# A change to a kernel

A Trainium2 kernel in Tile for eight cores. Each change is traced through the code before it is run; then its result is given, and at the end why.

## The inputs

From the reference program:

~~~python
D_MODEL = 1024
BATCH = 1
SEQ = 2048
DEPTH = 1
D_MIX = D_MODEL
D_HYENA = D_MIX // 2
D_POOL = D_MIX - D_HYENA
HYENA_ORDER = 2
SHORT_CONV = 3
FILTER_EMB = 33
FILTER_HIDDEN = 64
FILTER_INNER = 2
DECAY_TARGET = 1e-2
FAST_DECAY_PCT = 0.3
SLOW_DECAY_PCT = 1.5
POOL_WINDOWS = (2, 4, 8, 16)
N_POOL_GROUPS = len(POOL_WINDOWS)
POOL_GROUP = D_POOL // N_POOL_GROUPS
D_HY_STREAMS = (HYENA_ORDER + 1) * D_HYENA
D_IN_PROJ = D_HY_STREAMS + D_HYENA + 2 * D_POOL
DEEPNORM_ALPHA = (2.0 * DEPTH) ** 0.25
DEEPNORM_BETA = (8.0 * DEPTH) ** -0.25
LN_EPS = 1e-5
kernel_name = "hybrid_hyena_pool_adaln_deepnorm_encoder"
_drawn_inputs = setup_float32
def setup_float32(seed: int = 0) -> dict:
    key = jax.random.key(0)
    ks = jax.random.split(key, 21)
    f32 = jnp.float32
    def nrm(k, shape, scale):
        return jax.random.normal(k, shape, f32) * scale
    n = DEPTH
    return {
        "x": nrm(ks[0], (BATCH, SEQ, D_MODEL), 1.0),
        "c": nrm(ks[1], (BATCH, D_MODEL), 1.0),
        "w_ada": nrm(ks[2], (n, D_MODEL, 3 * D_MODEL), 0.5 * D_MODEL ** -0.5),
        "b_ada": nrm(ks[3], (n, 3 * D_MODEL), 0.02),
        "w_in": nrm(ks[4], (n, D_MODEL, D_IN_PROJ), D_MODEL ** -0.5),
        "b_in": nrm(ks[5], (n, D_IN_PROJ), 0.02),
        "conv_w": nrm(ks[6], (n, SHORT_CONV, D_HY_STREAMS), SHORT_CONV ** -0.5),
        "conv_b": nrm(ks[7], (n, D_HY_STREAMS), 0.02),
        "filt_w1": nrm(ks[8], (n, FILTER_EMB, FILTER_HIDDEN), FILTER_EMB ** -0.5),
        "filt_b1": nrm(ks[9], (n, FILTER_HIDDEN), 0.1),
        "filt_w_inner": nrm(ks[10], (n, FILTER_INNER, FILTER_HIDDEN, FILTER_HIDDEN), FILTER_HIDDEN ** -0.5),
        "filt_b_inner": nrm(ks[11], (n, FILTER_INNER, FILTER_HIDDEN), 0.1),
        "filt_w_out": nrm(ks[12], (n, FILTER_HIDDEN, HYENA_ORDER * 2 * D_HYENA),
                          FILTER_HIDDEN ** -0.5 * (SEQ / 8.0) ** -0.5),
        "filt_freq": 1.0 + nrm(ks[13], (n, FILTER_HIDDEN), 0.1),
        "hyena_bias": nrm(ks[14], (n, HYENA_ORDER, D_HYENA), 1.0),
        "pool_w": nrm(ks[15], (n, N_POOL_GROUPS, POOL_GROUP, POOL_GROUP), POOL_GROUP ** -0.5),
        "pool_scale": 1.0 + nrm(ks[16], (n, D_POOL), 0.1),
        "w_out": nrm(ks[17], (n, D_MIX, D_MODEL), D_MIX ** -0.5 * DEEPNORM_BETA),
        "b_out": nrm(ks[18], (n, D_MODEL), 0.02),
        "ln_g": 1.0 + nrm(ks[19], (n, D_MODEL), 0.05),
        "ln_b": nrm(ks[20], (n, D_MODEL), 0.02),
    }
def setup_float32(seed=0):
    import zlib
    import numpy as np
    out = dict(_drawn_inputs(seed))
    spreads = {}
    factors = {'b_in': 3.832, 'pool_scale': 8.0, 'b_out': 8.0, 'ln_b': 2.95}
    for name, (base, spread) in spreads.items():
        noise = np.random.default_rng([zlib.crc32(name.encode()), seed]).standard_normal(out[name].shape)
        drawn = base * np.exp(spread * noise) if base else spread * noise
        out[name] = jnp.asarray(drawn.astype(out[name].dtype))
    for name, factor in factors.items():
        out[name] = (out[name] * factor).astype(out[name].dtype)
    return out
def setup_inputs():
    return {k: jnp.asarray(v).astype(jnp.bfloat16) for k, v in setup_float32(0).items()}
~~~

## The kernel

This version passes the check below. Parts that the changes do not touch are left out, as marked.

~~~python
import math
from contextlib import ExitStack
import ml_dtypes
import numpy as np
import concourse.bass as bass
import concourse.tile as tile
from concourse import mybir
from concourse.libnrt import PhysicalAddress, get_dma_mask_from_physical, logical_to_physical_core_id
BF = mybir.dt.bfloat16
F32 = mybir.dt.float32
ACT = mybir.ActivationFunctionType
ALU = mybir.AluOpType
GROUPS = [list(range(8))]
L = 2048
N = 4096
MAGIC = 12582912.0
TWO_PI_DOWN = 6.283185
# ... lines 18 to 29 left out
    return np.ascontiguousarray(np.asarray(a, dtype=np.float64).astype(np.float32).astype(ml_dtypes.bfloat16))
def _constants():
# ... lines 32 to 37 left out
    zt = z.reshape(8, 2, 2, 64, 33)
    out["z"] = _bf(zt.transpose(0, 4, 1, 3, 2).reshape(8, 33, 256))
    lo, hi = math.log(1e-2) / 1.5, math.log(1e-2) / 0.3
# ... lines 41 to 47 left out
    dec = sign[None] * np.exp(-tt[None] * delta[:, None, None])
    dec = dec.reshape(8, 32, 2, 64, 64).transpose(0, 2, 3, 4, 1)
# ... lines 50 to 73 left out
    c_, s_ = np.cos(phi), np.sin(phi)
    bf = np.zeros((2, 64, 32, 2, 64))
# ... lines 76 to 80 left out
    bi = np.zeros((2, 64, 32, 2, 64))
# ... lines 82 to 88 left out
    for win in WINDOWS:
# ... lines 90 to 92 left out
        def block(ti, to, width):
            src = np.arange(128 * ti, 128 * ti + 128)[:, None]
            dst = to + np.arange(width)[None, :]
# ... lines 96 to 102 left out
_C = _constants()
def kernel(tc, ins, outs):
    nc = tc.nc
    out = outs[0]
    ins = {k: v[tuple(slice(None) for _ in v.shape)] for k, v in ins.items()}
    cst = {k: nc.inline_tensor(v, name="c_" + k) for k, v in _C.items()}
# ... lines 109 to 111 left out
    with ExitStack() as es:
        pool = es.enter_context(tc.sbuf_pool(name="sb", bufs=1))
        pool2 = es.enter_context(tc.sbuf_pool(name="sb2", bufs=2))
        psA = es.enter_context(tc.psum_pool(name="psA", bufs=4))
        psB = es.enter_context(tc.psum_pool(name="psB", bufs=4))
        es.enter_context(tc.manual_schedule(engines={ET.SP, ET.Pool, ET.Activation, ET.PE, ET.DVE}))
        def ps(p=psA, dtype=F32):
            if dtype == BF:
                return p.tile([128, 1024], BF, tag="ps", name="psb")
            return p.tile([128, 512], F32, tag="ps", name="psf")
        def sb(shape, name, dtype=BF, tag=None):
            return pool.tile(shape, dtype, name=name, tag=tag or name)
        PADL = 2
        mats = sb([128, 1024], "mats")
        ID = mats[:, 0:128]
        FA = mats[:, 128:256]
        FU = mats[:, 256:512]
        AI = mats[:, 512:768]
        AI2 = mats[:, 768:1024]
        rows = sb([8, 128], "crows")
        wada = sb([128, 8, 384], "wada", tag="wz")
        xst = [sb([128, 4, 1024], "xst0", tag="bfm"), sb([128, 4, 1024], "xst1", tag="bim")]
        xown = sb([128, 1024], "xown", tag="z1")
        brow = sb([3, 128], "brow")
        zt = sb([33, 256], "zt")
        w1 = sb([33, 64], "w1")
        wi = sb([128, 2, 128], "wi")
        frows = sb([4, 64], "frows")
        wfo = sb([128, 2, 64], "wfo")
        hbias = sb([128, 2, 64], "hbias")
        dec = sb([128, 64, 32], "dec", tag="dR")
        wsb = sb([128, 8, 384], "wsb")
        wsm = sb([128, 8, 384], "wsm", tag="wz")
        wpin = sb([128, 8, 128], "wpin")
        pw = sb([128, 64], "pw")
        vrows = sb([6, 6, 64], "vrows")
        band = sb([128, 640], "band")
        hE = sb([128, 64, 64], "hE", tag="hEkre")
        wv = w_in[0].rearrange("(k p) (s q) -> p k s q", p=128, q=512)
        wfv = ins["filt_w_out"][0].rearrange("p (o r c) -> p o r c", o=2, r=2)
        def xtile(n):
            return xst[n // 4][:, n % 4, :]
        def load_x(n):
            for h in range(2):
                nc.sync.dma_start(out=xtile(n)[:, 512 * h:512 * h + 512], in_=x[0, 128 * n:128 * n + 128, 512 * h:512 * h + 512])
        warm = sb([128, 1], "warm", F32)
        nc.vector.memset(warm[:], 0.0)
        pidg = nc.gpsimd.partition_id()
        nc.gpsimd.memset(wi[:], 0.0)
        nc.gpsimd.memset(vrows[:], 0.0)
        nc.scalar.dma_start(out=rows[:], in_=ins["c"].rearrange("o (k p) -> (o k) p", p=128))
        nc.scalar.dma_start(out=mats[:, 0:128], in_=cst["mats"][:, 0:128])
# ... lines 164 to 169 left out
        pid = nc.sync.partition_id()
# ... lines 171 to 178 left out
        nc.gpsimd.dma_start(out=vrows[1:4, 0:3, :], in_=ins["conv_w"][0].rearrange("j (s q) -> j s q", q=512)[:, :, bass.ds(pidg * 64, 64)])
        nc.gpsimd.dma_start(out=vrows[4:5, 0:3, :], in_=ins["conv_b"].rearrange("o (s q) -> o s q", q=512)[:, :, bass.ds(pidg * 64, 64)])
        nc.gpsimd.dma_start(out=vrows[5:6, 4, :], in_=ins["pool_scale"])
        xg = x[0].rearrange("(h i s b) d -> h i s b d", h=2, i=2, s=8)[1]
        for i in range(2):
            nc.sync.dma_start(out=xown[64 * i:64 * i + 64, :], in_=xg[i, bass.ds(pid, 1), :, :].rearrange("s b d -> (s b) d"))
        for n in range(2):
# ... lines 186 to 195 stand in the diff
        nc.vector.memset(hE[64:128, :, 0:32], 0.0)
        pA = sb([128, 2052], "pA", tag="pA")
        sA = sb([128, 2048], "sA", tag="sA")
        pB = sb([64, 2052], "pB")
        q1A = sb([128, 2048], "q1A", tag="qA")
        q1B = sb([64, 2048], "q1B")
        sB = sb([64, 2048], "sB")
        for t_ in (pA, pB):
            nc.vector.memset(t_[:, 0:PADL], 0.0)
            nc.vector.memset(t_[:, PADL + 2048:PADL + 2050], 0.0)
        drA = nc.dram_tensor("drA", [2, 32, 4096], BF)
        zz = sb([128, 2, 1024], "zz", tag="zz")
# ... lines 208 to 223 stand in the diff
        nc.scalar.activation(out=sc[:], in_=pt[:, 0:8], func=ACT.Silu)
        nc.tensor.transpose(pt[:, 8:11], brow[:], ID[0:3, 0:3])
        bada = sb([128, 3], "bada", F32)
        nc.vector.tensor_copy(bada[:], pt[:, 8:11])
        pm = ps(psB)
        for m in range(3):
# ... lines 230 to 232 left out
        msend = sb([128, 3], "msend", F32)
        nc.vector.tensor_add(msend[:], pm[:, 0:3], bada[:])
        pf = ps(psB)
        for h in range(2):
            nc.tensor.matmul(pf[64 * h:64 * h + 64, 0:4], lhsT=frows[:], rhs=ID[0:4, 0:4], start=True, stop=True)
        fs = sb([128, 1], "fs", F32)
        nc.vector.tensor_scalar(out=fs[:], in0=pf[:, 0:1], scalar1=1.0 / (2 * math.pi), scalar2=None, op0=ALU.mult)
        fb = sb([128, 3], "fb", F32)
        nc.vector.tensor_scalar(out=fb[:], in0=pf[:, 1:4], scalar1=fs[:], scalar2=None, op0=ALU.mult)
# ... lines 242 to 291 stand in the diff
        nc.vector.tensor_scalar(out=sc1[:], in0=mod[:, 8:16], scalar1=1.0, scalar2=None, op0=ALU.add)
        shb = sb([128, 8], "shb")
# ... lines 294 to 301 stand in the diff
            lo = 64 if m == 2 else 0
            pb = ps(psB)
            for k in range(8):
                nc.tensor.matmul(pb[lo:128, 0:1], lhsT=wsb[:, k, 128 * m + lo:128 * m + 128], rhs=shb[:, k:k + 1], start=(k == 0), stop=(k == 7))
            nc.vector.tensor_add(pbias[m][lo:128, :], pb[lo:128, 0:1], vecs[m][lo:128, 0:1])
            if m < 2:
                nc.vector.scalar_tensor_tensor(out=q1b[m][:], in0=pbias[m][:], scalar=vecs[m][:, 2:3], in1=vecs[m][:, 4:5], op0=ALU.mult, op1=ALU.add)
# ... lines 309 to 311 left out
        CUTS = (0, 510, 1022, 1534, 2048)
        def conv_ops(m, np_, p, q1, dst, i):
            v = vecs[m]
            lo, hi = CUTS[i], CUTS[i + 1]
            n = hi - lo
            sl = slice(512 * i, 512 * i + 512)
            ops = []
            if m:
                ops.append(lambda: nc.vector.tensor_scalar(out=q1[0:np_, sl], in0=p[0:np_, PADL + 512 * i:PADL + 512 * i + 512], scalar1=v[0:np_, 2:3],
                                                           scalar2=v[0:np_, 4:5], op0=ALU.mult, op1=ALU.add))
            t_ = {}
            def first():
                t_[0], t_[1] = (pool2.tile([128, 514], BF, name="cq%d" % q) for q in range(2))
                nc.vector.tensor_scalar(out=t_[0][0:np_, 0:n], in0=p[0:np_, PADL + lo - 1:PADL + hi - 1], scalar1=v[0:np_, 1:2], scalar2=None, op0=ALU.mult)
            ops.append(first)
            ops.append(lambda: nc.vector.tensor_scalar(out=t_[1][0:np_, 0:n], in0=p[0:np_, PADL + lo + 1:PADL + hi + 1], scalar1=v[0:np_, 3:4], scalar2=None, op0=ALU.mult))
            ops.append(lambda: nc.vector.tensor_add(t_[0][0:np_, 0:n], q1[0:np_, lo:hi], t_[0][0:np_, 0:n]))
            ops.append(lambda: nc.vector.tensor_add(dst[0:np_, lo:hi], t_[0][0:np_, 0:n], t_[1][0:np_, 0:n]))
            return ops
        def proj_vx(i):
# ... lines 332 to 338 stand in the diff
            if i:
                eng = nc.sync if i == 3 else nc.gpsimd
                lo, hi = (0, 512) if i == 1 else ((512, 1024) if i == 2 else (1024, 2048))
                for h in range(2):
                    eng.dma_start(
                        out=drA[h, lo // 64:hi // 64, :].rearrange("a (c b) -> c a b", b=64),
                        in_=sA[64 * h:64 * h + 64, lo:hi].rearrange("p (a b) -> p a b", b=64))
        kk = sb([128, 64, 64], "kk", tag="kkkim")
        wfog = wfo[:].rearrange("p o (g c) -> p c o g", c=2)
        def taps_mm(bb):
            pk = ps(psB)
            for b8 in range(8):
                b = 8 * bb + b8
                for c2 in range(2):
                    nc.tensor.matmul(pk[64 * c2:64 * c2 + 64, 64 * b8:64 * b8 + 64], lhsT=hE[:, b, :],
                                     rhs=wfog[:, c2, :, :], start=True, stop=True)
            return pk
        def taps_mul(bb, pk):
            nc.vector.tensor_mul(
                kk[:, :, 8 * bb:8 * bb + 8].rearrange("p (o g) b -> p b o g", o=2),
                pk[:].rearrange("p (b o g) -> p b o g", b=8, o=2),
                dec[:, 8 * bb:8 * bb + 8, :].unsqueeze(2).to_broadcast([128, 8, 2, 32]))
            if bb == 0:
                for c2 in range(2):
                    p0 = 64 * c2
                    nc.vector.tensor_add(
                        kk[p0:p0 + 1, :, 0], kk[p0:p0 + 1, :, 0],
                        hbias[p0:p0 + 1, :, :].rearrange("p o (g c) -> p c (o g)", c=2)[:, c2, :])
        gbc = sb([128, 1024], "gbc")
        def gate_rows(h):
            pgb = ps(psB)
            for i in range(4):
# ... lines 371 to 430 stand in the diff
        nc.sync.dma_start(out=wsb[:, :, 320:384], in_=wv[:, :, 5, bass.ds(pid * 64, 64)])
        nc.sync.dma_start(out=wo[:, 0:4, :], in_=ins["w_out"][0, 0:512, :].rearrange("(k p) n -> p k n", p=128))
        nc.sync.dma_start(out=band[:], in_=cst["band"][bass.ds(pid // 2, 1), :, :].rearrange("o p f -> (o p) f"))
        nc.sync.dma_start(out=bob[:], in_=ins["b_out"].to_broadcast([128, 1024]))
        nc.sync.dma_start(out=xres[:], in_=x[0].rearrange("(j s p) d -> s p j d", j=2, s=8)[bass.ds(pid, 1), :, :, :].rearrange("s p j d -> (s p) j d"))
        for t_, nm in ((lng, "ln_g"), (lnb, "ln_b")):
            nc.sync.dma_start(out=t_[:], in_=ins[nm].to_broadcast([128, 1024]))
# ... lines 438 to 476 stand in the diff
        pg2 = sb([128, 2052], "pg2", tag="pA")
        pgT = sb([128, 16, 128], "pgT", tag="sA")
# ... lines 479 to 543 stand in the diff
                def mm(lo, hi, b, off, start, stop):
                    nc.tensor.matmul(pq[:, 64 * (lo - a0):64 * (hi - a0)], lhsT=B_[b], rhs=pgT[:, lo + off:hi + off, 0:64],
                                     start=start, stop=stop, skip_group_check=True)
                if h:
                    mm(a0, a1, 3, -1, True, False)
                    mm(15, 16, 2, 0, False, False)
                    mm(a0, m1, 4, 1, False, False)
                else:
                    mm(a0, a1, 4, 1, True, False)
# ... lines 553 to 560 stand in the diff
                cc.remote_dma_broadcast_einops(recv[:], src[:].rearrange("p (j s) c -> p j s c", j=2), remote_sem=cc.sems[0],
                                               rearrange="R p j S c -> S p j R c")
                cc.wait_inc(cc.sems[0], 16, acquire=[recv[:]])
            return recv
        def to_lhs(recv, name, p):
            yT = sb([128, 2, 4, 128], name)
            pt_ = ps(p, BF)
            for j in range(2):
# ... lines 569 to 572 left out
                else:
                    nc.scalar.copy(yT[:, j, :, :], pt_[:, 512 * j:512 * j + 512])
            return yT
        work = []
        def fill(us):
            while us > 0 and work:
                try:
# ... lines 580 to 594 stand in the diff
            yield
        def long_conv(o, zin):
            ga = pool.tile([128, 32, 64], BF, name="ga", tag="zga")
            def stage_a(q):
                pa = ps()
                for i in range(4):
                    g = 4 * q + i
                    for ri in range(2):
                        nc.tensor.matmul(pa[64 * ri:64 * ri + 64, 128 * i:128 * i + 128], lhsT=zin[:, 64 * g:64 * g + 64],
                                         rhs=FU[:, 128 * ri:128 * ri + 128], start=True, stop=True)
                return pa
            def evac_a(q, pa):
                d = ga[:].rearrange("p k (c g) -> p g c k", c=4)[:, 4 * q:4 * q + 4, :, :]
                s_ = pa[:].rearrange("p (g c k) -> p g c k", c=4, k=32)
                if q % 2:
                    nc.vector.tensor_copy(d, s_)
# ... lines 611 to 619 stand in the diff
                for i in range(8):
                    k1 = 8 * q + i
                    nc.tensor.matmul(pu[:, 64 * i:64 * i + 64], lhsT=bfm[:, k1, :], rhs=ga[:, k1, :], start=True, stop=True)
                return pu
            def mult(q, pu):
                p12 = pool2.tile([128, 1024], BF, name="p12", tag="mlph")
# ... lines 626 to 631 left out
            def stage_q(q, p12):
                pq = ps()
                for i in range(8):
                    k1 = 8 * q + i
                    sl = slice(64 * i, 64 * i + 64)
# ... lines 637 to 639 left out
            def evac_q(q, pq):
                d = Q[:, :, 8 * q:8 * q + 8].rearrange("p (g c) k -> p k c g", c=4)
                s_ = pq[:].rearrange("p (k c g) -> p k c g", c=4, g=16)
                if q % 2:
                    nc.vector.tensor_copy(d, s_)
                else:
                    nc.scalar.copy(d, s_)
# ... lines 647 to 673 stand in the diff
                pr_ = ps(psA, BF)
                for i in range(8):
                    g = 8 * h + i
                    nc.tensor.transpose(pr_[:, 128 * i:128 * i + 128], Qf[:, 128 * g:128 * g + 128], ID)
                d = R[:, 8 * h:8 * h + 8, :, :].rearrange("p g r b -> p (g r b)")
                if h:
# ... lines 680 to 691 stand in the diff
        for h in range(2):
            py = ps()
            for ri in range(2):
# ... lines 695 to 703 stand in the diff
            py = ps()
            for i in range(8):
                g = 8 * h + i
                for ri in range(2):
                    for par in range(2):
                        nc.tensor.matmul(py[64 * par:64 * par + 64, 64 * i:64 * i + 64], lhsT=R[:, g, ri, :],
# ... lines 710 to 732 left out
        for j in range(2):
            s1 = sb([128, 2], f"s1{j}", F32)
            s2 = sb([128, 2], f"s2{j}", F32)
            for n in range(2):
                hv = xr[:, j, 512 * n:512 * n + 512]
# ... lines 738 to 753 left out
            for n in range(2):
                sl = slice(512 * n, 512 * n + 512)
# ... lines 756 to 759 left out
        with tc.collective(replica_groups=GROUPS, shared_outs=[allr[0][:], allr[1][:]], sems=4) as cc:
            for arm in tc.SwitchCoreId([ET.Pool], n=256):
                base = arm.logical - arm.logical % 8
                dst = logical_to_physical_core_id(base, arm.node_id_4, trn_type="TRN2")
                pa = PhysicalAddress.from_phys(dst, node_id=arm.node_id_4)
                mask = get_dma_mask_from_physical(arm.pa.phys, dst)
                rk = arm.logical % 8
                for j in range(2):
                    for n in range(2):
                        cc.remote_dma(allr[j][:, n, rk, :], res[:, j, 512 * n:512 * n + 512], remote_sem=cc.sems[2 * j + n], pid=pa.pnc, routing_id=pa.rid, dma_engine_mask=mask)
                if rk == 0:
                    for j in range(2):
                        n_inc = sum(bin(get_dma_mask_from_physical(
                            logical_to_physical_core_id(base + r, arm.node_id_4, trn_type="TRN2"), dst)).count("1") for r in range(8))
                        for n in range(2):
                            cc.wait_inc(cc.sems[2 * j + n], n_inc, acquire=[allr[j][:, n, :, :]])
# ... lines 776 to 780 left out
~~~

## The check

Each version is built for the chip and then run in the instruction-level simulator with its race detector on. The run must end, and the outputs must be finite and agree with the reference within bounds. A version can fail by a data race, a semaphore race, a deadlock, NaN or inf, wrong values, a read of memory that it has not written, or a refusal by the build. The simulator fills memory that was never written with NaN and refuses most reads of bytes that still belong to an earlier tile. Tile gives a tile its slot at its first write; tiles of one tag take their slots in the order in which the code first writes them, while other ready work may be reordered; a deadlock over slots is found when the kernel is built.

## Change 1, to the kernel above

~~~diff
--- before.py
+++ after.py
@@ -186,10 +186,12 @@
             load_x(n)
         for s_ in (0, 1):
             nc.sync.dma_start(out=wsb[:, :, 64 * s_:64 * s_ + 64], in_=wv[:, :, s_, bass.ds(pid * 64, 64)])
-        for n in range(2, 8):
+        for n in range(2, 5):
             load_x(n)
         for r in range(2):
             nc.sync.dma_start(out=wfo[64 * r:64 * r + 64, :, :], in_=wfv[:, :, r, bass.ds(pid * 64, 64)])
+        for n in range(5, 8):
+            load_x(n)
         eps = sb([128, 1], "eps", F32)
         nc.vector.memset(eps[:], 1e-5)
         nc.vector.memset(hE[0:64, :, 32:64], 0.0)
@@ -208,16 +210,20 @@
         U = pool.tile([128, 8, 1024], BF, tag="bigA", name="U")
         Ug = pool.tile([128, 2, 8, 512], BF, tag="bigB", name="Ug")
         uown = sb([128, 2, 8, 64], "uown", tag="yp")
-        def xt(n, act=False):
+        def xt_mm(n):
             px = ps(psA, BF)
             for k in range(8):
                 nc.tensor.transpose(px[:, 128 * k:128 * k + 128], xtile(n)[:, 128 * k:128 * k + 128], ID)
+            return px
+        def xt_ev(n, px, act=False):
             d = U[:, :, 128 * n:128 * n + 128]
             s_ = px[:].rearrange("p (k t) -> p k t", k=8)
             if act:
                 nc.scalar.copy(d, s_)
             else:
                 nc.vector.tensor_copy(d, s_)
+        def xt(n, act=False):
+            xt_ev(n, xt_mm(n), act)
         pt = ps(psB, BF)
         nc.tensor.transpose(pt[:, 0:8], rows[:], ID[0:8, 0:8])
         sc = sb([128, 8], "sc")
@@ -242,50 +248,11 @@
         hsend = sb([64, 256], "hsend")
         modT = sb([128, 8, 3], "modT", F32)
         hrecv = sb([64, 8, 256], "hrecv", tag="zga")
-        hprev = None
-        for layer in range(3):
-            pp = ps(psB)
-            if layer == 0:
-                for h in range(2):
-                    nc.tensor.matmul(pp[64 * h:64 * h + 64, 0:128], lhsT=w1[:], rhs=zt[:, 128 * h:128 * h + 128], start=True, stop=True)
-            else:
-                nc.tensor.matmul(pp[:, 0:128], lhsT=wi[:, layer - 1, :], rhs=hprev[:], start=True, stop=True)
-            y = pool2.tile([128, 128], F32, name="mlpy")
-            nc.scalar.activation(out=y[:], in_=pp[:, 0:128], func=ACT.Identity, scale=fs[:], bias=fb[:, layer:layer + 1])
-            r = pool2.tile([128, 128], F32, name="mlpr")
-            nc.vector.tensor_scalar(out=r[:], in0=y[:], scalar1=MAGIC, scalar2=MAGIC, op0=ALU.add, op1=ALU.subtract)
-            nc.vector.tensor_sub(r[:], y[:], r[:])
-            if layer < 2:
-                hprev = pool2.tile([128, 128], BF, name="mlph")
-                nc.scalar.activation(out=hprev[:], in_=r[:], func=ACT.Sin, scale=TWO_PI_DOWN)
-            else:
-                for h in range(2):
-                    nc.scalar.activation(out=hsend[:].rearrange("p (b a) -> p b a", a=4)[:, :, 2 * h:2 * h + 2],
-                                         in_=r[64 * h:64 * h + 64, :].rearrange("p (b a) -> p b a", a=2), func=ACT.Sin, scale=TWO_PI_DOWN)
-            if layer == 0:
-                px = ps(psA, BF)
-                for k in range(8):
-                    nc.tensor.transpose(px[:, 128 * k:128 * k + 128], xown[:, 128 * k:128 * k + 128], ID)
-                nc.vector.tensor_copy(uown[:].rearrange("p i k b -> p k i b"), px[:].rearrange("p (k i b) -> p k i b", k=8, i=2))
-            elif layer == 1:
-                xt(0, True)
-            else:
-                xt(1)
-        with tc.collective(replica_groups=GROUPS, shared_outs=[modT[:], hrecv[:], Ug[:]], sems=4) as cc:
-            cc.remote_dma_broadcast_einops(modT[:], msend[:], remote_sem=cc.sems[0], repeat="R p f -> S p R f")
-            cc.wait_inc(cc.sems[0], 16, acquire=[modT[:]])
-            cc.remote_dma_broadcast_einops(hrecv[:], hsend[:], remote_sem=cc.sems[1], repeat="R p f -> S p R f")
-            cc.wait_inc(cc.sems[1], 16, acquire=[hrecv[:]])
-            for i in range(2):
-                cc.remote_dma_broadcast_einops(Ug[:, i, :, :], uown[:, i, :, :].rearrange("p k b -> p (k b)"),
-                                               remote_sem=cc.sems[2 + i], repeat="R p f -> S p R f")
-                if i == 0:
-                    nc.gpsimd.dma_start(out=dec[:], in_=cst["dec"][bass.ds(pidg, 1), :, :].rearrange("o p f -> (o p) f"))
-                    for r in range(2):
-                        nc.gpsimd.dma_start(out=hbias[64 * r:64 * r + 1, :, :], in_=ins["hyena_bias"])
-            for i in range(2):
-                cc.wait_inc(cc.sems[2 + i], 16, acquire=[Ug[:, i, :, :]])
+        vecs = [sb([128, 6], f"vec{m}", F32) for m in range(3)]
         mod = modT[:].rearrange("p r f -> p (r f)")
+        sc1 = sb([128, 8], "sc1", F32)
+        shb = sb([128, 8], "shb")
+        gateb = sb([128, 8], "gateb")
         q1b = [sb([128, 1], f"q1b{m}", F32) for m in range(2)]
         pbias = [sb([128, 1], f"pbias{m}", F32) for m in range(3)]
         sc1 = sb([128, 8], "sc1", F32)
@@ -294,8 +261,8 @@
         nc.vector.tensor_copy(shb[:], mod[:, 0:8])
         gateb = sb([128, 8], "gateb")
         nc.vector.tensor_copy(gateb[:], mod[:, 16:24])
-        def prep_scale(m):
-            for k in range(8):
+        def prep_scale(m, ks):
+            for k in ks:
                 nc.vector.tensor_scalar(out=wsm[:, k, 128 * m:128 * m + 128], in0=wsb[:, k, 128 * m:128 * m + 128],
                                         scalar1=sc1[:, k:k + 1], scalar2=None, op0=ALU.mult)
         def prep_bias(m):
@@ -332,7 +299,10 @@
             pj = ps(psB)
             project(0, i, pj, range(8))
             nc.scalar.activation(out=pA[:, PADL + 512 * i:PADL + 512 * i + 512], in_=pj[:], func=ACT.Identity, bias=pbias[0][:])
-            nc.scalar.activation(out=q1A[:, 512 * i:512 * i + 512], in_=pj[:], func=ACT.Identity, scale=vecs[0][:, 2:3], bias=q1b[0][:])
+            if i < 3:
+                nc.scalar.activation(out=q1A[:, 512 * i:512 * i + 512], in_=pj[:], func=ACT.Identity, scale=vecs[0][:, 2:3], bias=q1b[0][:])
+            else:
+                nc.vector.tensor_scalar(out=q1A[:, 512 * i:512 * i + 512], in0=pj[:], scalar1=vecs[0][:, 2:3], scalar2=q1b[0][:], op0=ALU.mult, op1=ALU.add)
         def conv_vx(i):
             for f in conv_ops(0, 128, pA, q1A, sA, i):
                 f()
@@ -371,60 +341,111 @@
                 k = 4 * h + i
                 nc.tensor.matmul(pgb[:, 128 * i:128 * i + 128], lhsT=gateb[:, k:k + 1].to_broadcast([128, 128]), rhs=ID, start=True, stop=True)
             nc.scalar.copy(gbc[:, 512 * h:512 * h + 512], pgb[:])
-        bfm = sb([128, 32, 128], "bfm")
-        bim = sb([128, 32, 128], "bim")
-        wo = sb([128, 8, 1024], "wo")
-        xres = sb([128, 2, 1024], "xres")
-        lng = sb([128, 1024], "lng")
-        lnb = sb([128, 1024], "lnb")
-        bob = sb([128, 1024], "bob")
-        prep_scale(0)
-        xt(2, True)
-        xt(3)
-        vecs = []
-        pv = ps(psB, BF)
-        for m in range(3):
-            nc.tensor.transpose(pv[:, 8 * m:8 * m + 6], vrows[:, 2 * m:2 * m + 2, :].rearrange("r s q -> r (s q)"), ID[0:6, 0:6])
-        for m in range(3):
-            v = sb([128, 6], f"vec{m}", F32)
-            nc.vector.tensor_copy(v[:], pv[:, 8 * m:8 * m + 6])
-            vecs.append(v)
-        prep_bias(0)
-        proj_vx(0)
-        xt(4)
-        xt(5)
-        xt(6, True)
-        xt(7)
-        nc.sync.dma_start(out=mats[:, 128:1024], in_=cst["mats"][:, 128:1024])
+        hprev = [None]
+        def mlp_mm(layer):
+            pp = ps(psB)
+            if layer == 0:
+                for h in range(2):
+                    nc.tensor.matmul(pp[64 * h:64 * h + 64, 0:128], lhsT=w1[:], rhs=zt[:, 128 * h:128 * h + 128], start=True, stop=True)
+            else:
+                nc.tensor.matmul(pp[:, 0:128], lhsT=wi[:, layer - 1, :], rhs=hprev[0][:], start=True, stop=True)
+            y = pool2.tile([128, 128], F32, name="mlpy")
+            nc.scalar.activation(out=y[:], in_=pp[:, 0:128], func=ACT.Identity, scale=fs[:], bias=fb[:, layer:layer + 1])
+            return y
+        def mlp_sin(layer, y):
+            r = pool2.tile([128, 128], F32, name="mlpr")
+            nc.vector.tensor_scalar(out=r[:], in0=y[:], scalar1=MAGIC, scalar2=MAGIC, op0=ALU.add, op1=ALU.subtract)
+            nc.vector.tensor_sub(r[:], y[:], r[:])
+            if layer < 2:
+                hprev[0] = pool2.tile([128, 128], BF, name="mlph")
+                nc.scalar.activation(out=hprev[0][:], in_=r[:], func=ACT.Sin, scale=TWO_PI_DOWN)
+            else:
+                for h in range(2):
+                    nc.scalar.activation(out=hsend[:].rearrange("p (b a) -> p b a", a=4)[:, :, 2 * h:2 * h + 2],
+                                         in_=r[64 * h:64 * h + 64, :].rearrange("p (b a) -> p b a", a=2), func=ACT.Sin, scale=TWO_PI_DOWN)
+        y_ = mlp_mm(0)
+        px = ps(psA, BF)
+        for k in range(8):
+            nc.tensor.transpose(px[:, 128 * k:128 * k + 128], xown[:, 128 * k:128 * k + 128], ID)
+        mlp_sin(0, y_)
+        nc.vector.tensor_copy(uown[:].rearrange("p i k b -> p k i b"), px[:].rearrange("p (k i b) -> p k i b", k=8, i=2))
+        x0 = xt_mm(0)
+        y_ = mlp_mm(1)
+        xt_ev(0, x0)
+        mlp_sin(1, y_)
+        y_ = mlp_mm(2)
+        x1 = xt_mm(1)
         hv = hrecv[:].rearrange("p r (b i) -> p r b i", i=4)
-        nc.vector.tensor_copy(hE[0:64, :, 0:32].rearrange("p b (r i) -> p r b i", i=4), hv)
-        nc.vector.tensor_copy(hE[64:128, ::-1, ::-1][:, :, 0:32].rearrange("p b (r i) -> p r b i", i=4), hv)
-        conv_vx(0)
-        proj_vx(1)
+        with tc.collective(replica_groups=GROUPS, shared_outs=[modT[:], hrecv[:], Ug[:]], sems=4) as cc:
+            cc.remote_dma_broadcast_einops(modT[:], msend[:], remote_sem=cc.sems[0], repeat="R p f -> S p R f")
+            cc.wait_inc(cc.sems[0], 16, acquire=[modT[:]])
+            nc.vector.tensor_scalar(out=sc1[:], in0=mod[:, 8:16], scalar1=1.0, scalar2=None, op0=ALU.add)
+            nc.vector.tensor_copy(shb[:], mod[:, 0:8])
+            prep_scale(0, range(3))
+            mlp_sin(2, y_)
+            cc.remote_dma_broadcast_einops(hrecv[:], hsend[:], remote_sem=cc.sems[1], repeat="R p f -> S p R f")
+            prep_scale(0, range(3, 8))
+            xt_ev(1, x1, True)
+            xt(2)
+            xt(3, True)
+            pv = ps(psB, BF)
+            for m in range(3):
+                nc.tensor.transpose(pv[:, 8 * m:8 * m + 6], vrows[:, 2 * m:2 * m + 2, :].rearrange("r s q -> r (s q)"), ID[0:6, 0:6])
+            for m in range(3):
+                nc.vector.tensor_copy(vecs[m][:], pv[:, 8 * m:8 * m + 6])
+            prep_bias(0)
+            xt(4)
+            xt(5, True)
+            proj_vx(0)
+            xt(6)
+            xt(7, True)
+            cc.wait_inc(cc.sems[1], 16, acquire=[hrecv[:]])
+            conv_vx(0)
+            nc.vector.tensor_copy(hE[0:64, :, 0:32].rearrange("p b (r i) -> p r b i", i=4), hv)
+            nc.vector.tensor_copy(hE[64:128, ::-1, ::-1][:, :, 0:32].rearrange("p b (r i) -> p r b i", i=4), hv)
+            proj_vx(1)
+            nc.vector.tensor_copy(gateb[:], mod[:, 16:24])
+            for i in range(2):
+                cc.remote_dma_broadcast_einops(Ug[:, i, :, :], uown[:, i, :, :].rearrange("p k b -> p (k b)"),
+                                               remote_sem=cc.sems[2 + i], repeat="R p f -> S p R f")
+                if i == 0:
+                    nc.gpsimd.dma_start(out=dec[:], in_=cst["dec"][bass.ds(pidg, 1), :, :].rearrange("o p f -> (o p) f"))
+                    for r in range(2):
+                        nc.gpsimd.dma_start(out=hbias[64 * r:64 * r + 1, :, :], in_=ins["hyena_bias"])
+            bfm = sb([128, 32, 128], "bfm")
+            bim = sb([128, 32, 128], "bim")
+            wo = sb([128, 8, 1024], "wo")
+            xres = sb([128, 2, 1024], "xres")
+            lng = sb([128, 1024], "lng")
+            lnb = sb([128, 1024], "lnb")
+            bob = sb([128, 1024], "bob")
+            nc.gpsimd.dma_start(out=mats[:, 128:1024], in_=cst["mats"][:, 128:1024])
+            nc.gpsimd.dma_start(out=bfm[:], in_=cst["bf"][:, :].rearrange("p (k m) -> p k m", m=128))
+            for s_, dst in ((2, 128), (3, 192)):
+                nc.gpsimd.dma_start(out=wsb[:, :, dst:dst + 64], in_=wv[:, :, s_, bass.ds(pidg * 64, 64)])
+            nc.gpsimd.dma_start(out=bim[:], in_=cst["bi"][:, :].rearrange("p (k m) -> p k m", m=128))
+            for i in range(2):
+                cc.wait_inc(cc.sems[2 + i], 16, acquire=[Ug[:, i, :, :]])
         conv_vx(1)
+        pks = [taps_mm(bb) for bb in range(3)]
+        proj_vx(2)
+        taps_mul(0, pks[0])
+        taps_mul(1, pks[1])
+        conv_vx(2)
+        taps_mul(2, pks[2])
+        pks = [taps_mm(bb) for bb in range(3, 6)]
+        taps_mul(3, pks[0])
+        proj_vx(3)
+        taps_mul(4, pks[1])
+        conv_vx(3)
+        nc.gpsimd.tensor_mul(wsm[:, :, 128:256], wsb[:, :, 128:256], sc1[:].unsqueeze(2).to_broadcast([128, 8, 128]))
+        taps_mul(5, pks[2])
+        for bb in range(6, 8):
+            taps_mul(bb, taps_mm(bb))
         gate_rows(0)
-        pks = [taps_mm(bb) for bb in range(2)]
         gate_rows(1)
-        proj_vx(2)
-        for bb in range(2):
-            taps_mul(bb, pks[bb])
-        conv_vx(2)
-        pks = [taps_mm(bb) for bb in range(2, 5)]
-        proj_vx(3)
-        for bb in range(2, 4):
-            taps_mul(bb, pks[bb - 2])
-        for s_, dst in ((2, 128), (3, 192)):
-            nc.sync.dma_start(out=wsb[:, :, dst:dst + 64], in_=wv[:, :, s_, bass.ds(pid * 64, 64)])
-        nc.sync.dma_start(out=bfm[:], in_=cst["bf"][:, :].rearrange("p (k m) -> p k m", m=128))
-        nc.gpsimd.tensor_mul(wsm[:, :, 128:256], wsb[:, :, 128:256], sc1[:].unsqueeze(2).to_broadcast([128, 8, 128]))
-        taps_mul(4, pks[2])
-        pks = [taps_mm(bb) for bb in range(5, 8)]
-        conv_vx(3)
-        for bb in range(5, 8):
-            taps_mul(bb, pks[bb - 5])
         for h in range(2):
             nc.sync.dma_start(out=zz[:, h, :], in_=drA[h, :, :].rearrange("a (c f) -> (a c) f", c=4))
-        nc.sync.dma_start(out=bim[:], in_=cst["bi"][:, :].rearrange("p (k m) -> p k m", m=128))
         nc.sync.dma_start(out=wo[:, 4:8, :], in_=ins["w_out"][0, 512:1024, :].rearrange("(k p) n -> p k n", p=128))
         nc.sync.dma_start(out=wpin[:], in_=wv[:, :, 4, bass.ds((pid // 2) * 128, 128)])
         nc.sync.dma_start(out=pw[:], in_=ins["pool_w"].rearrange("o g c d -> (o g c) d"))
@@ -438,39 +459,60 @@
         gaf = sb([128, 32, 128], "gaf", tag="gafxr")
         kre = sb([128, 2, 32, 64], "kre", tag="hEkre")
         kim = sb([128, 2, 32, 64], "kim", tag="kkkim2")
+        late = []
+        pend = [0]
+        def post(n):
+            while n > 0 and late:
+                late.pop(0)()
+                n -= 1
+        def sync():
+            post(len(late))
+        def psw(dtype=F32):
+            while pend[0] >= 3:
+                post(1)
+            pend[0] += 1
+            return ps(psB, dtype)
+        def done():
+            pend[0] -= 1
+        def evac(*fns):
+            late.extend(fns[:-1])
+            def last():
+                fns[-1]()
+                done()
+            late.append(last)
+        def cp(eng, d, s_):
+            if eng == 0:
+                return lambda: nc.vector.tensor_copy(d, s_)
+            return lambda: nc.scalar.copy(d, s_)
         def spectrum_a(o):
             for q in range(4 * o, 4 * o + 4):
-                pg = ps(psB)
+                pg = psw()
                 for i in range(8):
                     og = 8 * q + i
                     for ri in range(2):
                         nc.tensor.matmul(pg[64 * ri:64 * ri + 64, 64 * i:64 * i + 64], lhsT=kk[:, og, :],
                                          rhs=FA[:, 64 * ri:64 * ri + 64], start=True, stop=True)
-                yield 0.7
-                dst = gaf[:, :, 16 * q:16 * q + 16].rearrange("p k c -> p c k")
-                srcp = pg[:].rearrange("p (c k) -> p c k", k=32)
-                if q % 2:
-                    nc.scalar.copy(dst, srcp)
-                else:
-                    nc.vector.tensor_copy(dst, srcp)
+                evac(cp(q % 2, gaf[:, :, 16 * q:16 * q + 16].rearrange("p k c -> p c k"), pg[:].rearrange("p (c k) -> p c k", k=32)))
+                yield 0.45
         def spectrum_b(o):
+            sync()
             for q in range(4):
-                pr = ps(psB)
+                pr = psw()
                 for i in range(8):
                     k1 = 8 * q + i
                     nc.tensor.matmul(pr[:, 64 * i:64 * i + 64], lhsT=bfm[:, k1, :], rhs=gaf[:, k1, 64 * o:64 * o + 64], start=True, stop=True)
-                yield 0.5
                 kq = slice(8 * q, 8 * q + 8)
                 prv = pr[:].rearrange("p (k c) -> p k c", c=64)
-                nc.vector.tensor_copy(kre[0:64, o, kq, :], prv[0:64])
-                nc.scalar.copy(kim[64:128, o, kq, :], prv[64:128])
+                evac(cp(0, kre[0:64, o, kq, :], prv[0:64]), cp(1, kim[64:128, o, kq, :], prv[64:128]))
                 if q % 2:
                     k2q = slice(8 * q - 8, 8 * q + 8)
-                    nc.gpsimd.tensor_copy(kre[64:128, o, k2q, :], kre[0:64, o, k2q, :])
-                    nc.vector.tensor_scalar(out=kim[0:64, o, k2q, :], in0=kim[64:128, o, k2q, :], scalar1=-1.0, scalar2=None, op0=ALU.mult)
+                    late.append(lambda k2q=k2q: (nc.vector if o else nc.gpsimd).tensor_copy(kre[64:128, o, k2q, :], kre[0:64, o, k2q, :]))
+                    late.append(lambda k2q=k2q: nc.vector.tensor_scalar(out=kim[0:64, o, k2q, :], in0=kim[64:128, o, k2q, :], scalar1=-1.0, scalar2=None, op0=ALU.mult))
+                yield 0.45
         def drain(g):
             for _ in g:
-                pass
+                post(1)
+            sync()
         sg = sb([64, 2048], "sg", tag="qA")
         G2T = sb([128, 16, 64], "G2T")
         wpT = sb([128, 8, 128], "wpT")
@@ -479,65 +521,70 @@
         yp = sb([128, 16, 64], "yp", tag="yp")
         xr = sb([128, 2, 1024], "xr", F32, tag="gafxr")
         gob = sb([128, 1024], "gob", F32)
-        later = []
         def work_x2():
             for i in range(4):
-                pj = ps(psB)
+                pj = psw()
                 project(1, i, pj, range(4))
                 yield 1.05
                 project(1, i, pj, range(4, 8))
+                sl = slice(512 * i, 512 * i + 512)
+                evac(lambda sl=sl, i=i, pj=pj: nc.scalar.activation(out=pB[:, PADL + 512 * i:PADL + 512 * i + 512], in_=pj[0:64, :], func=ACT.Identity, bias=pbias[1][0:64, :]),
+                     lambda sl=sl, i=i, pj=pj: nc.scalar.activation(out=sg[:, sl], in_=pj[64:128, :], func=ACT.Silu, bias=pbias[1][64:128, :]))
+                late.extend(conv_ops(1, 64, pB, q1B, sB, i))
+                lo, hi = CUTS[i], CUTS[i + 1]
+                late.append(lambda lo=lo, hi=hi: nc.gpsimd.tensor_mul(sB[:, lo:hi], sB[:, lo:hi], sg[:, lo:hi]))
                 yield 1.05
-                sl = slice(512 * i, 512 * i + 512)
-                nc.scalar.activation(out=pB[:, PADL + 512 * i:PADL + 512 * i + 512], in_=pj[0:64, :], func=ACT.Identity, bias=pbias[1][0:64, :])
-                nc.scalar.activation(out=sg[:, sl], in_=pj[64:128, :], func=ACT.Silu, bias=pbias[1][64:128, :])
-                later.extend(conv_ops(1, 64, pB, q1B, sB, i))
-                lo, hi = CUTS[i], CUTS[i + 1]
-                later.append(lambda lo=lo, hi=hi: nc.gpsimd.tensor_mul(sB[:, lo:hi], sB[:, lo:hi], sg[:, lo:hi]))
-                if i in (1, 2):
-                    later.append(lambda i=i: scale_wo((8 - i,)))
         def scale_wo(ks):
             for k in ks:
                 nc.gpsimd.tensor_mul(wo[:, k, :], wo[:, k, :], gbc[:])
             if 0 in ks:
                 nc.gpsimd.tensor_mul(gob[:], gbc[:], bob[:])
         def work_g2():
-            pgt = ps(psB, BF)
+            sync()
+            pgt = psw(BF)
             for i in range(16):
                 nc.tensor.transpose(pgt[:, 64 * i:64 * i + 64], sB[:, 128 * i:128 * i + 128], ID[0:64, 0:64])
+            evac(cp(1, G2T[:].rearrange("p i c -> p (i c)"), pgt[:]))
             yield 1.0
-            nc.scalar.copy(G2T[:].rearrange("p i c -> p (i c)"), pgt[:])
-        def work_pool_w():
-            ppt = ps(psB, BF)
+        def work_pool_w1():
+            ppt = psw(BF)
             for k in range(8):
                 nc.tensor.transpose(ppt[:, 128 * k:128 * k + 128], wpin[:, k, :], ID)
+            evac(cp(1, wpT[:].rearrange("p k d -> p (k d)"), ppt[:]))
             yield 0.6
-            nc.scalar.copy(wpT[:].rearrange("p k d -> p (k d)"), ppt[:])
+        def work_pool_w2():
+            sync()
             prep_bias(2)
-            nc.gpsimd.tensor_mul(wsm[:, :, 320:384], wsb[:, :, 320:384], sc1[:].unsqueeze(2).to_broadcast([128, 8, 64]))
-            yield 0.9
-            pwe = ps(psB)
+            pwe = psw()
             for k in range(8):
                 nc.tensor.matmul(pwe[:, 64 * k:64 * k + 64], lhsT=wpT[:, k, :], rhs=pw[:], start=True, stop=True)
-            yield 0.6
-            nc.vector.tensor_mul(wsm[:, :, 256:320], pwe[:].rearrange("p (k c) -> p k c", c=64), sc1[:].unsqueeze(2).to_broadcast([128, 8, 64]))
+            s8 = sc1[:].unsqueeze(2).to_broadcast([128, 8, 64])
+            evac(lambda: nc.vector.tensor_mul(wsm[:, :, 256:320], pwe[:].rearrange("p (k c) -> p k c", c=64), s8))
+            late.append(lambda: nc.vector.tensor_mul(wsm[:, :, 320:384], wsb[:, :, 320:384], s8))
+            yield 1.0
         def work_pool():
+            sync()
             for i in range(4):
-                pj = ps(psB)
+                pj = psw()
                 project(2, i, pj, range(4))
                 yield 1.05
                 project(2, i, pj, range(4, 8))
+                sl = slice(512 * i, 512 * i + 512)
+                evac(lambda sl=sl, pj=pj: nc.scalar.activation(out=pg2[0:64, sl], in_=pj[0:64, :], func=ACT.Identity, scale=vecs[2][0:64, 5:6]),
+                     lambda sl=sl, pj=pj: nc.scalar.activation(out=pg2[64:128, sl], in_=pj[64:128, :], func=ACT.Silu, bias=pbias[2][64:128, :]))
                 yield 1.05
-                sl = slice(512 * i, 512 * i + 512)
-                nc.scalar.activation(out=pg2[0:64, sl], in_=pj[0:64, :], func=ACT.Identity, scale=vecs[2][0:64, 5:6])
-                nc.scalar.activation(out=pg2[64:128, sl], in_=pj[64:128, :], func=ACT.Silu, bias=pbias[2][64:128, :])
+        def work_pool_t():
+            sync()
             for h in range(2):
-                ptt = ps(psB, BF)
+                ptt = psw(BF)
                 for i in range(8):
                     nc.tensor.transpose(ptt[:, 128 * i:128 * i + 128], pg2[:, 128 * (8 * h + i):128 * (8 * h + i) + 128], ID)
+                evac(cp(0, pgT[:, 8 * h:8 * h + 8, :].rearrange("p i c -> p (i c)"), ptt[:]))
                 yield 0.6
-                nc.vector.tensor_copy(pgT[:, 8 * h:8 * h + 8, :].rearrange("p i c -> p (i c)"), ptt[:])
+        def work_band():
+            sync()
             for h in range(2):
-                pq = ps(psB)
+                pq = psw()
                 a0, a1 = 8 * h, 8 * h + 8
                 m0, m1 = max(a0, 1), min(a1, 15)
                 B_ = [band[:, 128 * b:128 * b + 128] for b in range(5)]
@@ -553,8 +600,8 @@
                     mm(0, 1, 0, 0, False, False)
                     mm(m0, a1, 3, -1, False, False)
                 mm(m0, m1, 1, 0, False, True)
-                yield 1.0
-                nc.vector.tensor_mul(yp[:, 8 * h:8 * h + 8, :], pq[:].rearrange("p (i c) -> p i c", c=64), pgT[:, 8 * h:8 * h + 8, 64:128])
+                evac(lambda h=h, pq=pq: nc.vector.tensor_mul(yp[:, 8 * h:8 * h + 8, :], pq[:].rearrange("p (i c) -> p i c", c=64), pgT[:, 8 * h:8 * h + 8, 64:128]))
+                yield 0.9
         def exchange(src, name):
             recv = sb([128, 2, 8, 64], name, tag="z1" if name == "yhr" else name)
             with tc.collective(replica_groups=GROUPS, shared_outs=[recv[:]], sems=1) as cc:
@@ -580,15 +627,6 @@
                     us -= next(work[0])
                 except StopIteration:
                     work.pop(0)
-        def post(n):
-            for _ in range(n):
-                if later:
-                    later.pop(0)()
-        def flush_later():
-            while later:
-                later.pop(0)()
-            return
-            yield
         def call(f, *a):
             f(*a)
             return
@@ -611,9 +649,9 @@
                 else:
                     nc.scalar.copy(d, s_)
             for q in range(4):
-                pa = stage_a(q)
-                evac_a(q, pa)
-            fill(1.5)
+                evac_a(q, stage_a(q))
+            post(2)
+            fill(1.3)
             Q = pool.tile([128, 64, 32], BF, name="Q")
             def stage_u(q):
                 pu = ps()
@@ -647,27 +685,29 @@
             pu0 = stage_u(0)
             pu1 = stage_u(1)
             m0 = mult(0, pu0)
-            fill(1.0)
+            fill(1.3)
             m1 = mult(1, pu1)
             pq0 = stage_q(0, m0)
             pu2 = stage_u(2)
-            post(4)
+            post(2)
+            evac_q(0, pq0)
             m2 = mult(2, pu2)
-            evac_q(0, pq0)
-            fill(0.5)
+            fill(0.7)
             pq1 = stage_q(1, m1)
             pu3 = stage_u(3)
+            post(2)
             evac_q(1, pq1)
             m3 = mult(3, pu3)
-            post(4)
-            fill(0.5)
+            fill(0.7)
             pq2 = stage_q(2, m2)
+            post(2)
             evac_q(2, pq2)
-            fill(0.6)
+            fill(0.7)
             pq3 = stage_q(3, m3)
+            post(2)
             evac_q(3, pq3)
-            fill(1.0)
-            post(4)
+            fill(1.2)
+            post(2)
             Qf = Q[:].rearrange("p c k -> p (c k)")
             R = pool.tile([128, 16, 2, 64], BF, name="R", tag="dR")
             for h in range(2):
@@ -680,12 +720,14 @@
                     nc.scalar.copy(d, pr_[:])
                 else:
                     nc.vector.tensor_copy(d, pr_[:])
-            fill(1.0)
+            post(3)
+            fill(1.3)
             return R
         prep_bias(1)
-        work += [work_x2(), work_pool_w(), spectrum_a(1), flush_later(), call(scale_wo, (5, 4, 3, 2, 1, 0)), work_g2(), spectrum_b(1), work_pool()]
-        fill(2.1)
+        work += [work_x2(), work_pool_w1(), spectrum_a(1), work_pool_w2(), spectrum_b(1), work_pool(), work_g2(), work_pool_t(), work_band()]
+        scale_wo((7, 6, 5, 4))
         drain(spectrum_a(0))
+        fill(1.0)
         drain(spectrum_b(0))
         R = long_conv(0, zz[:, 0, :])
         z1 = sb([128, 1024], "z1")
@@ -695,9 +737,13 @@
                 nc.tensor.matmul(py[:], lhsT=AI[:, 128 * ri:128 * ri + 128], rhs=R[:, 8 * h:8 * h + 8, ri, :],
                                  start=(ri == 0), stop=(ri == 1))
             nc.vector.tensor_mul(z1[:, 512 * h:512 * h + 512], py[:], zz[:, 1, 512 * h:512 * h + 512])
-        fill(10.0)
+        post(3)
+        fill(1.3)
+        post(3)
         R = long_conv(1, z1)
         fill(100.0)
+        sync()
+        scale_wo((3, 2, 1, 0))
         nc.scalar.activation(out=warm[:], in_=eps[:], func=ACT.Sqrt)
         y2 = sb([128, 16, 64], "y2", tag="wpT")
         for h in range(2):
~~~

### Trace

1. The hunks, in order.
(a) The x loads 5 to 7 go behind the `wfo` loads on the sync queue.
(b) `xt` splits into `xt_mm` (PE into psA) and `xt_ev` (evacuation into `U`).
(c) The filter MLP loop and the first collective leave their place. `vecs`, `mod`, `sc1`, `shb` and `gateb` are declared where they stood.
(d) `prep_scale` takes a range `ks`.
(e) In `proj_vx`, `q1A` of trip 3 is made on DVE.
(f) The MLP returns as `mlp_mm` and `mlp_sin`. The collective returns around much compute, with `mats`, `bfm`, `bim` and part of `wsb` loaded from gpsimd. The taps are reordered.
(g) A `late` queue with `pend`, `psw` and `evac` replaces `later` over psB, and the generators are split.
(h) The `fill` and `post` counts change, and `scale_wo` is called in two places.

2. Hunk (a). Does any reader of `xtile(5..7)` come before its load? The readers are `xt(5, True)`, `xt(6)` and `xt(7, True)`, all traced after the loads. `wfo` is first read in `taps_mm`. The move changes only the order on one queue.

3. Hunk (b). `xt_mm(n)` writes one 2 KiB bank (1024 bf16) by eight transposes, and `xt_ev` reads that `px`. `xt` calls one and then the other, as before. For x0, `xt_mm(0)` comes before `mlp_mm(1)` and `xt_ev(0, x0)` after it. psA has four slots, while `px` for `xown`, x0 and x1 are three tiles, each with an evacuation written later. No slot there needs a reader that comes after its next owner.

4. Hunk (c), by line numbers, because this region decides who writes `modT`. The hunk header is `-242,50 +248,11`, so old lines 242 to 291 become new lines 248 to 258. The eleven new lines are `hsend`, `modT`, `hrecv`, `vecs`, `mod`, `sc1`, `shb`, `gateb`, `q1b`, `pbias`, and again `sc1 = sb([128, 8], "sc1", F32)`, which is a context line. The old line after it, 292, is printed in the kernel: `nc.vector.tensor_scalar(out=sc1[:], in0=mod[:, 8:16], scalar1=1.0, ...)`. Line 293 is `shb = sb([128, 8], "shb")`. Both lie between hunks, so they stay, as new lines 259 and 260.

5. The next hunk begins at `-294,8 +261,8`. Its context lines are `nc.vector.tensor_copy(shb[:], mod[:, 0:8])`, `gateb = sb([128, 8], "gateb")` and `nc.vector.tensor_copy(gateb[:], mod[:, 16:24])`. They carry no minus sign, so they stay too. Three DVE reads of `mod` remain at their old place.

6. Who writes `modT` before those reads? `mod` is `modT[:].rearrange("p r f -> p (r f)")`, a view of the fp32 tile `modT` of [128, 8, 3]. Columns 8:16 are 32 bytes per partition within its 96. The only printed write is `cc.remote_dma_broadcast_einops(modT[:], msend[:], remote_sem=cc.sems[0], ...)`, with the arrival taken by `cc.wait_inc(cc.sems[0], 16, acquire=[modT[:]])`. In the old text both stood in the removed block above line 292. In the new text both stand inside `with tc.collective(...)`, after `prep_scale`, `prep_bias`, `proj_vx`, `taps_mm`, `gate_rows` and the MLP have been defined or traced, far below line 259.

7. Could lines left out write `modT`? The tile is created at `modT = sb([128, 8, 3], "modT", F32)`, a line of this same hunk. Between it and line 259 the new text has only `sb` declarations and the view, which write nothing. No unseen line lies between creation and the first read. Its tag is its own name, so no earlier tile filled it under that name either.

8. Can the scheduler move the collective's write ahead of the read? Dependencies follow the traced order: the read comes first, so the later write is a write after that read and must wait for it. The read cannot receive the broadcast data. It takes bytes that have no writer, under a tile whose first write is still to come. This holds on every core and every schedule.

9. Does the later rewrite of `sc1`, `shb` and `gateb` heal this? Inside the collective, after the wait, `sc1`, `shb` and `gateb` are written again from valid `mod`, so the final values would be right. The three early instructions still run and read unwritten bytes: `mod[:, 8:16]`, `mod[:, 0:8]` and `mod[:, 16:24]`. The check lists such a read as a failure by itself, so the dead results do not matter. The doubled declarations are harmless: the first `sc1`, `shb` and `gateb` tiles are never written, so they claim no slot, and the names are bound to the second ones.

10. Remaining places: (d) and (e). `prep_scale(0, range(3))` and `range(3, 8)` cover k 0 to 7, as before. In `proj_vx(3)` DVE reads `pj` in PSUM with two fp32 pointer scalars and writes bf16 SBUF, one PSUM tensor input, which is legal. ACT reads the same bank for `pA`, and the Trainium skill's page "PSUM — Partial Sum Buffer" says two engines on one bank and quadrant collide even when both read. Tile orders two engines within one tensor's bank, which closes it.

11. Hunk (f). `mlp_mm(2)` needs `hprev[0]`, set by `mlp_sin(1, y_)`. `hsend` is written by `mlp_sin(2, y_)` ahead of the second broadcast, and `uown` before its own. `vecs[m]` is written before `prep_bias(0)`. `bfm` reuses the slot of `xst[0]`, and `bim` that of `xst[1]`; their DMAs come after `xt(7, True)`, the last x reader. `FA` and `FU` come from the `mats` DMA, traced before their users. `hE` is filled after the wait on `cc.sems[1]`, ahead of `taps_mm`.

12. Hunk (g). Can `while pend[0] >= 3: post(1)` spin with `late` empty? Each generator queues its `evac` before it asks for another tile. Only an unfinished `work_x2` tile can be open without one, so at `pend` 3 at least two `done` calls lie in `late`. The loop ends. psB has four slots, enough for three open tiles.

13. Hunk (h). `fill(100.0)` and `sync()` empty both lists before the visible final stage, and `scale_wo((3, 2, 1, 0))` adds k 0 to 3 to the earlier 4 to 7, with `gob` made at 0. Each row is scaled once.

14. Weighing. The certain fault is the leftover DVE line at new 259, which reads `modT` ahead of its only writer. Nothing else found precedes it. A build that objects to a tile without a slot, or a NaN report from that same read, are lesser ways for it to be named. The forecast is a read of memory never written.

Verdict before the run: it reads memory that it has not written, or goes out of bounds (chance of passing: 3 in 100).

### Result

The version read memory that it had not written, or went out of bounds.

~~~text
concourse.bass_interp.WorkerFailure: Worker process crashed during simulation: 1 (exit code 1), 2 (exit code 1), 3 (exit code 1), 4 (exit code 1), 5 (exit code 1), 6 (exit code 1), 7 (exit code 1), 8 (exit code 1)
Worker 1 raised RuntimeError: Attempt to read data for sbuf tensor modT_236 (id: 45) accessed memory that's uninitialized
(The other workers' errors are in this exception's `raised`, and on stderr.)
~~~

## Trying a fix

Steps 4 to 9 already found this fault. The message's `modT_236` is the tile `modT`, and worker 1 stops on a read of its uninitialized bytes. The context lines still read `mod` ahead of the moved broadcast. The three early reads must go.

~~~diff
--- before.py
+++ after.py
@@ -256,10 +256,4 @@
         q1b = [sb([128, 1], f"q1b{m}", F32) for m in range(2)]
         pbias = [sb([128, 1], f"pbias{m}", F32) for m in range(3)]
-        sc1 = sb([128, 8], "sc1", F32)
-        nc.vector.tensor_scalar(out=sc1[:], in0=mod[:, 8:16], scalar1=1.0, scalar2=None, op0=ALU.add)
-        shb = sb([128, 8], "shb")
-        nc.vector.tensor_copy(shb[:], mod[:, 0:8])
-        gateb = sb([128, 8], "gateb")
-        nc.vector.tensor_copy(gateb[:], mod[:, 16:24])
         def prep_scale(m, ks):
             for k in ks:
~~~

The first reads of `mod` now follow the wait on `cc.sems[0]`, and `sc1`, `shb` and `gateb` keep one declaration and one writer each. No tile or count is added. The main risk is a hidden second fault. `spectrum_b(1)` is unfinished when `long_conv(1)` starts, but its first `fill(1.3)` emits the last quarter and `work_pool` calls `sync()` before `mult(0, pu0)`. Compute inside the collective is untested, so a pass is likely but not sure. Chance of passing: 80 in 100.

The patched version passed the check.

The patched version ended with finite outputs within bounds, which confirms the cause. It was not run on a chip. The patch cures the fault: it deletes the three early reads and the duplicate tiles, and adds no order. It gives up no overlap and no part of the change. The printed code shows no other place to mend. The run tested all the hunks together and proves none alone, nor does it single out the forecast's order of `spectrum_b(1)` and `mult(0, pu0)`.

## Why change 1 failed

Most reads of a tile need an earlier write in the code's order, and `acquire=` covers later accesses of the buffer, not those traced before it. The first half comes from the check's text and the message, the second from the settled behaviour of `cc.wait_inc`. Before the change, the same lines stood below the collective and its wait.

On a chip (not run) the code suggests no wrong result: `sc1`, `shb` and `gateb` are each rewritten from valid data before their use, so the early values are dead.

The trace in hindsight. The forecast was right, by the true cause. Steps 4 to 6 decided it: they recovered the unchanged lines, between two hunks and in the context of one, and found them above the only printed write of `modT`.

Step 12 is false in "Only an unfinished `work_x2` tile can be open without one": `work_pool` also does `psw()`, `project(2, i, pj, range(4))` and a `yield` before its `evac`. The conclusion holds, since only one such generator is part-way at a time, leaving at least two `done` calls queued at `pend` 3.

The result settles step 14's doubt: the build accepted the tile, and the simulator refused the read. The build also ran the Python loop of step 12 to its end. The failing run left open what the instructions of steps 10 to 13 compute. The patched version keeps them unchanged and passed, so together they give outputs within the bounds.

To carry over. When a change moves a collective down, look for every reader of its received buffer, through views such as `mod`, including unchanged lines between hunks, and confirm that the write and its wait still come first.
